# First feed-forward layer: weight prefetch at kernel start, with the up projection's second chunk staged in a spare buffer

A Trainium2 kernel in raw Bass, reviewed for correctness before it was run.

## The reference

~~~python
import math
import jax, jax.numpy as jnp
from jax import lax
import numpy as np
D_MODEL = 1024
BATCH = 1
SEQ = 256
DEPTH = 1
HEAD_DIM = 64
N_HEADS_MOBA = 8
N_HEADS_RWKV = 8
W_MOBA = N_HEADS_MOBA * HEAD_DIM
W_RWKV = N_HEADS_RWKV * HEAD_DIM
MOBA_BLOCK = 256
MOBA_TOPK = 3
Q_CHUNK = 32
NUM_BUCKETS = 32
MAX_DISTANCE = 1024
D_FF = 2816
DECAY_LORA = 64
AAA_LORA = 64
GATE_LORA = 160
RMS_EPS = 1e-6
GN_EPS = HEAD_DIM * 1e-5
IN_COLS = 3 * W_MOBA + 3 * W_RWKV + 2 * D_MODEL
kernel_name = "hybrid_moba_rwkv7_macaron"
def rms_norm(x, g):
    xf = x.astype(jnp.float32)
    y = xf * lax.rsqrt(jnp.mean(xf * xf, axis=-1, keepdims=True) + RMS_EPS)
    return (y * g.astype(jnp.float32)).astype(x.dtype)
def swiglu(h, w_gate, w_up, w_down):
    return (jax.nn.silu(h @ w_gate) * (h @ w_up)) @ w_down
def t5_bucket(dist):
    n = jnp.maximum(dist, 0)
    max_exact = NUM_BUCKETS // 2
    nf = jnp.maximum(n, max_exact).astype(jnp.float32)
    large = max_exact + (jnp.log(nf / max_exact) / math.log(MAX_DISTANCE / max_exact)
                         * (NUM_BUCKETS - max_exact)).astype(jnp.int32)
    large = jnp.minimum(large, NUM_BUCKETS - 1)
    return jnp.where(n < max_exact, n, large)
def shift_seq(z):
    return jnp.pad(z, ((0, 0), (1, 0), (0, 0)))[:, :-1]
def moba_attention(q, k, v, rel_bias):
    B, S, H, D = q.shape
    nb = -(-S // MOBA_BLOCK)
    s_pad = nb * MOBA_BLOCK
    pad = ((0, 0), (0, 0), (0, s_pad - S), (0, 0))
    q = jnp.pad(q.transpose(0, 2, 1, 3), pad)
    k = jnp.pad(k.transpose(0, 2, 1, 3), pad)
    v = jnp.pad(v.transpose(0, 2, 1, 3), pad)
    k_blocks = k.reshape(B, H, nb, MOBA_BLOCK, D)
    v_blocks = v.reshape(B, H, nb, MOBA_BLOCK, D)
    k_mean = jnp.mean(k_blocks.astype(jnp.float32), axis=3)
    topk = min(MOBA_TOPK, max(nb - 1, 1))
    n_chunks = s_pad // Q_CHUNK
    q_chunks = q.reshape(B, H, n_chunks, Q_CHUNK, D).transpose(2, 0, 1, 3, 4)
    bias_t = rel_bias.T
    head_ids = jnp.arange(H)[None, :, None, None, None]
    scale = D ** -0.5
    gather = jax.vmap(jax.vmap(lambda blocks, ix: blocks[ix]))
    key_off = jnp.arange(MOBA_BLOCK)
    def chunk(args):
        q_c, c = args
        start = c * Q_CHUNK
        t = start + jnp.arange(Q_CHUNK)
        blk = start // MOBA_BLOCK
        gate = jnp.einsum('bhqd,bhnd->bhqn', q_c.astype(jnp.float32), k_mean)
        gate = jnp.where(jnp.arange(nb) < blk, gate, -jnp.inf)
        _, idx = lax.top_k(gate, topk)
        valid = idx < blk
        k_sel = gather(k_blocks, idx)
        v_sel = gather(v_blocks, idx)
        kpos_sel = idx[..., None] * MOBA_BLOCK + key_off
        bias_sel = bias_t[head_ids, t5_bucket(t[:, None, None] - kpos_sel)]
        s_sel = (jnp.einsum('bhqd,bhqmkd->bhqmk', q_c, k_sel).astype(jnp.float32) * scale
                 + bias_sel.astype(jnp.float32))
        s_sel = jnp.where(valid[..., None], s_sel, -jnp.inf)
        k_own = lax.dynamic_index_in_dim(k_blocks, blk, axis=2, keepdims=False)
        v_own = lax.dynamic_index_in_dim(v_blocks, blk, axis=2, keepdims=False)
        dist_own = t[:, None] - (blk * MOBA_BLOCK + key_off)[None, :]
        bias_own = bias_t[:, t5_bucket(dist_own)]
        s_own = (jnp.einsum('bhqd,bhkd->bhqk', q_c, k_own).astype(jnp.float32) * scale
                 + bias_own.astype(jnp.float32))
        s_own = jnp.where(dist_own >= 0, s_own, -jnp.inf)
        logits = jnp.concatenate(
            [s_sel.reshape(B, H, Q_CHUNK, topk * MOBA_BLOCK), s_own], axis=-1)
        p = jax.nn.softmax(logits, axis=-1).astype(v.dtype)
        p_sel = p[..., :topk * MOBA_BLOCK].reshape(B, H, Q_CHUNK, topk, MOBA_BLOCK)
        p_own = p[..., topk * MOBA_BLOCK:]
        return (jnp.einsum('bhqmk,bhqmkd->bhqd', p_sel, v_sel)
                + jnp.einsum('bhqk,bhkd->bhqd', p_own, v_own))
    out = lax.map(chunk, (q_chunks, jnp.arange(n_chunks)))
    out = out.transpose(1, 0, 3, 2, 4).reshape(B, s_pad, H, D)[:, :S]
    return out.reshape(B, S, H * D)
def _rwkv_step(state, inp):
    r_t, w_t, k_t, v_t, a_t, b_t = inp
    sa = jnp.einsum('bhvk,bhk->bhv', state, a_t)
    state = (state * w_t[:, :, None, :] + sa[..., None] * b_t[:, :, None, :]
             + v_t[..., None] * k_t[:, :, None, :])
    y = jnp.einsum('bhvk,bhk->bhv', state, r_t)
    return state, y
def rwkv7_time_mix(h, r_p, k_p, v_p, mix_rkv, mix_wag, w_lora_a, w_lora_b, w0,
                   a_lora_a, a_lora_b, a0, g_lora_a, g_lora_b, k_k, k_a, r_k,
                   ln_x_w, ln_x_b):
    B, S, _ = h.shape
    H, N = N_HEADS_RWKV, HEAD_DIM
    r = r_p + (shift_seq(r_p) - r_p) * mix_rkv[0]
    k = k_p + (shift_seq(k_p) - k_p) * mix_rkv[1]
    v = v_p + (shift_seq(v_p) - v_p) * mix_rkv[2]
    dh = shift_seq(h) - h
    xw = h + dh * mix_wag[0]
    xa = h + dh * mix_wag[1]
    xg = h + dh * mix_wag[2]
    w_raw = -jax.nn.softplus(-(w0 + jnp.tanh(xw @ w_lora_a) @ w_lora_b)) - 0.5
    decay = jnp.exp(-jnp.exp(w_raw.astype(jnp.float32)))
    a = jax.nn.sigmoid(a0 + (xa @ a_lora_a) @ a_lora_b)
    g = jax.nn.sigmoid(xg @ g_lora_a) @ g_lora_b
    kk = (k * k_k).reshape(B, S, H, N).astype(jnp.float32)
    kk = kk / jnp.maximum(jnp.linalg.norm(kk, axis=-1, keepdims=True), 1e-12)
    k = k * (1.0 + (a - 1.0) * k_a)
    heads = lambda z: z.reshape(B, S, H, N).astype(jnp.float32)
    r_h, k_h, v_h, a_h, w_h = heads(r), heads(k), heads(v), heads(a), heads(decay)
    tb = lambda z: z.transpose(1, 0, 2, 3)
    state0 = jnp.zeros((B, H, N, N), jnp.float32)
    _, y = lax.scan(_rwkv_step, state0,
                    (tb(r_h), tb(w_h), tb(k_h), tb(v_h), tb(-kk), tb(kk * a_h)))
    y = y.transpose(1, 0, 2, 3)
    mu = jnp.mean(y, axis=-1, keepdims=True)
    var = jnp.mean(jnp.square(y - mu), axis=-1, keepdims=True)
    y = ((y - mu) * lax.rsqrt(var + GN_EPS)).reshape(B, S, H * N)
    y = y * ln_x_w.astype(jnp.float32) + ln_x_b.astype(jnp.float32)
    bonus = jnp.sum(r_h * k_h * r_k.astype(jnp.float32), axis=-1, keepdims=True) * v_h
    y = (y + bonus.reshape(B, S, H * N)).astype(h.dtype)
    return y * g
def _dense(k, shape, fan_in, scale=1.0):
    return jax.random.normal(k, shape, jnp.float32) * (scale * fan_in ** -0.5)
def setup_inputs(seed: int = 0) -> dict:
    key = jax.random.key(seed)
    ks = iter(jax.random.split(key, 48))
    L, D = DEPTH, D_MODEL
    nrm = lambda shape, s: s * jax.random.normal(next(ks), shape, jnp.float32)
    uni = lambda shape, lo, hi: jax.random.uniform(next(ks), shape, jnp.float32, lo, hi)
    return {
        "x": jax.random.normal(next(ks), (BATCH, SEQ, D), jnp.float32),
        "rel_bias": nrm((NUM_BUCKETS, N_HEADS_MOBA), 0.1),
        "norm_ffn1": 1.0 + nrm((L, D), 0.05),
        "ffn1_gate": _dense(next(ks), (L, D, D_FF), D),
        "ffn1_up": _dense(next(ks), (L, D, D_FF), D),
        "ffn1_down": _dense(next(ks), (L, D_FF, D), D_FF),
        "norm_mix": 1.0 + nrm((L, D), 0.05),
        "w_in": _dense(next(ks), (L, D, IN_COLS), D),
        "mix_rkv": uni((L, 3, W_RWKV), 0.0, 1.0),
        "mix_wag": uni((L, 3, D), 0.0, 1.0),
        "w_lora_a": _dense(next(ks), (L, D, DECAY_LORA), D),
        "w_lora_b": _dense(next(ks), (L, DECAY_LORA, W_RWKV), DECAY_LORA, 0.1),
        "w0": uni((L, W_RWKV), -6.5, -1.5),
        "a_lora_a": _dense(next(ks), (L, D, AAA_LORA), D),
        "a_lora_b": _dense(next(ks), (L, AAA_LORA, W_RWKV), AAA_LORA, 0.1),
        "a0": nrm((L, W_RWKV), 0.1),
        "g_lora_a": _dense(next(ks), (L, D, GATE_LORA), D),
        "g_lora_b": _dense(next(ks), (L, GATE_LORA, W_RWKV), GATE_LORA),
        "k_k": 0.85 + nrm((L, W_RWKV), 0.05),
        "k_a": 1.0 + nrm((L, W_RWKV), 0.05),
        "r_k": nrm((L, N_HEADS_RWKV, HEAD_DIM), 0.1),
        "ln_x_w": 1.0 + nrm((L, W_RWKV), 0.05),
        "ln_x_b": nrm((L, W_RWKV), 0.02),
        "proj_a": _dense(next(ks), (L, W_MOBA, D), W_MOBA),
        "proj_b": _dense(next(ks), (L, W_RWKV, D), W_RWKV),
        "w_out": _dense(next(ks), (L, D, D), D),
        "norm_ffn2": 1.0 + nrm((L, D), 0.05),
        "ffn2_gate": _dense(next(ks), (L, D, D_FF), D),
        "ffn2_up": _dense(next(ks), (L, D, D_FF), D),
        "ffn2_down": _dense(next(ks), (L, D_FF, D), D_FF),
        "norm_final": 1.0 + nrm((D,), 0.05),
    }
def reference(x, rel_bias, norm_ffn1, ffn1_gate, ffn1_up, ffn1_down, norm_mix, w_in,
              mix_rkv, mix_wag, w_lora_a, w_lora_b, w0, a_lora_a, a_lora_b, a0,
              g_lora_a, g_lora_b, k_k, k_a, r_k, ln_x_w, ln_x_b, proj_a, proj_b, w_out,
              norm_ffn2, ffn2_gate, ffn2_up, ffn2_down, norm_final):
    B, S, _ = x.shape
    splits = list(np.cumsum([W_MOBA, W_MOBA, W_MOBA, W_RWKV, W_RWKV, W_RWKV, D_MODEL])[:])
    for l in range(DEPTH):
        x = x + 0.5 * swiglu(rms_norm(x, norm_ffn1[l]), ffn1_gate[l], ffn1_up[l], ffn1_down[l])
        h = rms_norm(x, norm_mix[l])
        proj = h @ w_in[l]
        qa, ka, va, rb, kb, vb, ga, gb = jnp.split(proj, splits, axis=-1)
        to_heads = lambda z: z.reshape(B, S, N_HEADS_MOBA, HEAD_DIM)
        y_a = moba_attention(to_heads(qa), to_heads(ka), to_heads(va), rel_bias)
        y_b = rwkv7_time_mix(h, rb, kb, vb, mix_rkv[l], mix_wag[l], w_lora_a[l], w_lora_b[l],
                             w0[l], a_lora_a[l], a_lora_b[l], a0[l], g_lora_a[l],
                             g_lora_b[l], k_k[l], k_a[l], r_k[l], ln_x_w[l], ln_x_b[l])
        merged = jax.nn.sigmoid(ga) * (y_a @ proj_a[l]) + jax.nn.sigmoid(gb) * (y_b @ proj_b[l])
        x = x + merged @ w_out[l]
        x = x + 0.5 * swiglu(rms_norm(x, norm_ffn2[l]), ffn2_gate[l], ffn2_up[l], ffn2_down[l])
    return rms_norm(x, norm_final)
_drawn_inputs = setup_inputs
def setup_inputs(seed=0):
    import zlib
    import numpy as np
    out = dict(_drawn_inputs(seed))
    spreads = {}
    factors = {'rel_bias': 6.669,
     'w_lora_a': 8.0,
     'w_lora_b': 8.0,
     'a_lora_a': 4.762,
     'a_lora_b': 4.783,
     'a0': 4.563,
     'k_k': 5.559,
     'k_a': 3.994,
     'ln_x_w': 4.118,
     'ln_x_b': 8.0,
     'norm_ffn2': 2.935}
    for name, (base, spread) in spreads.items():
        noise = np.random.default_rng([zlib.crc32(name.encode()), seed]).standard_normal(out[name].shape)
        drawn = base * np.exp(spread * noise) if base else spread * noise
        out[name] = __import__('jax').numpy.asarray(drawn.astype(out[name].dtype))
    for name, factor in factors.items():
        out[name] = (out[name] * factor).astype(out[name].dtype)
    return out
~~~

## The kernel before

This version passed the check below.

Parts that the change does not touch are left out, as marked.

~~~python
from contextlib import ExitStack
import concourse.bass as bass
from concourse import mybir
import numpy as np
F32 = mybir.dt.float32
F32R = mybir.dt.float32r
ALU = mybir.AluOpType
ACT = mybir.ActivationFunctionType
P = 128
T = 256
D = 1024
KD = D // P
FF = 2816
FT = FF // P
W = 256
H = 8
HD = 64
WM = H * HD
HT = WM // P
C = 64
NCH = T // C
DL, AL, GL = 64, 64, 160
NB, MAXD = 32, 1024
RMS_EPS = 1e-6
GN_EPS = HD * 1e-5
NEG = -1e30
KS = (7, 7, 8)
NDOWN = len(KS) * D // W
EXP_HALF = float(np.exp(-0.5))
N_FFN1 = 0
N_DOWN1 = N_FFN1 + 2 * FF // W
N_RKV = N_DOWN1 + NDOWN
N_QK = N_RKV + 3 * WM // W
N_V = N_QK + 2 * WM // W
N_GATE = N_V + WM // W
N_PROJ = N_GATE + 2 * D // W
N_OUT = N_PROJ + D // W
N_FFN2 = N_OUT + D // W
N_DOWN2 = N_FFN2 + 2 * FF // W
N_ALL = N_DOWN2 + NDOWN
VECS = {}
# ... lines 42 to 45 left out
NVEC = sum(c for _, c in VECS.values())
CONSTS = ("ident", "mean_d", "head_sum", "head_mean")
C_EPS = 2 * P
C_FIRST = C_EPS + 2
CCOL = {name: i * P + (2 if i >= 2 else 0) for i, name in enumerate(CONSTS)}
CHUNK = ("sui", "centre", "low_a", "low_r", "g2", "lev2", "lev4", "lev8", "lev16", "lev32")
KCOL = {name: len(CONSTS) * P + 2 + i * C for i, name in enumerate(CHUNK)}
C_SUI = KCOL["sui"]
C_FOLD = len(CONSTS) * P + 2 + len(CHUNK) * C
C_HOT = C_FOLD + 2 * (GL - P)
C_NEG = C_HOT + 384
C_ALL = C_NEG + 384
# ... lines 58 to 85 left out
SIGNALS = """
# ... lines 87 to 107 left out
def trunk(nc, A, consts, out):
    bias_dram = nc.dram_tensor("bias_rows", (H, 16, 384), F32, kind="Internal").ap()
    with ExitStack() as ctx:
        def sb(name, shape, dt=F32, scope=ctx):
            return scope.enter_context(nc.sbuf_tensor(name, shape, dt))
        sg = {n: ctx.enter_context(nc.semaphore(n)) for n in SIGNALS}
        w_landed = [ctx.enter_context(nc.semaphore(f"w_landed{i}")) for i in range(2)]
        two = [ctx.enter_context(nc.psum_tensor(f"two{i}", [P, 2, 512], F32)) for i in range(4)]
# ... lines 116 to 140 left out
        rstd2 = rstd[:, 0:T].unsqueeze(1).to_broadcast([P, 2, T])
        def v(name, i):
            return vec[:, VECS[name][0] + i:VECS[name][0] + i + 1]
        with ExitStack() as sc:
            h_f = sb("h_f", [P, KD, T], scope=sc)
            sb("pad_f", [P, 48], scope=sc)
            hhi_f = sb("hhi_f", [P, KD, T], F32R, scope=sc)
            hlo_f = sb("hlo_f", [P, KD, T], F32R, scope=sc)
            silu = sb("silu", [P, 2, T], scope=sc)
            prod = sb("prod", [P, 2, T], scope=sc)
            hid_hi = sb("hid_hi_t", [P, FT, T], F32R, scope=sc)
            hid_lo = sb("hid_lo_t", [P, FT, T], F32R, scope=sc)
            out_tok = sb("out_tok", [P, 2, D], scope=sc)
            x_tok = sb("x_tok", [P, 2, D], scope=sc)
            raw2 = out_tok[:].rearrange("p a d -> p (a d)").rearrange("p (c w) -> p c w", c=KD)
            vec_rows = sb("vec_rows", [NVEC, P], scope=sc)
            rel = sb("rel", [NB, H], scope=sc)
            tok = sb("tok", [P, 8], scope=sc)
        with ExitStack() as mix:
            def mb(name, shape, dt=F32, scope=mix):
                return sb(name, shape, dt, scope)
            r = mb("r", [P, HT, T])
            k = mb("k", [P, HT, T])
            vv = mb("v", [P, HT, T])
            dec = mb("dec", [P, HT * NCH, C + 1])
            one = mb("one", [P, HT * NCH, C + 1])
            run = mb("run", [P, HT * NCH, C + 1])
            kkn = mb("kkn", [P, HT, T])
            tmp = mb("tmp", [P, HT, T])
            aa = mb("aa", [P, HT, T])
            AR = mb("AR", [P, 2, HT, T])
# ... lines 172 to 211 left out
            AXX = mb("AXX", [P, 4, 2, HT, C], scope=tokens_scope)
# ... lines 213 to 220 left out
            with ExitStack() as sc:
                NA = mb("NA", [P, 2, 2, HT, C], scope=sc)
                KK = mb("KK", [P, 2, 2, HT, 2 * C], scope=sc)
                G = mb("G", [P, 2, 2, HT, C], scope=sc)
# ... lines 225 to 227 left out
                BR = mb("BR", [P, 2, 2, 2, HT, C], scope=sc)
                RR, bct = BR[:, 0], BR[:, 1]
                kct = mb("kct", [P, 2, 2, HT, C], scope=sc)
                TT = vv[:].rearrange("p j t -> p (j t)").rearrange("p (J j s t) -> p s J j t", s=2, J=2, j=HT)
                TTs = vv[:].rearrange("p j t -> p (j t)").rearrange("p (J j a) -> p J j a", J=2, j=HT)
                IU = kkn[:].rearrange("p j t -> p (j t)").rearrange("p (s J j t) -> p s J j t", s=2, J=2, j=HT)
# ... lines 234 to 243 left out
        NORM_BANKS = (2, 3)
        Y_BANKS = (0, 4)
        PROJ_BANKS = ((6, 7), (0, 1))
        FINAL = ((0, 1), (5, 6))
        X_BANKS = (2, 3, 6, 7)
        yy = r
        GAINS = ("norm_ffn1", "norm_mix", "norm_ffn2", "norm_final")
# ... lines 251 to 260 left out
        FFN = ((0, N_FFN1, N_DOWN1), (1, N_FFN2, N_DOWN2))
        NG = FF // W
# ... lines 263 to 269 left out
        def _(sp):
            def load(n, half, slot, src, kts=KD, first=0):
                if not isinstance(n, int) or n >= 2:
                    sp.wait_ge(sg["lo_ready"], n - 1)
                sp.dma_start(raw[slot][:, first:first + kts], src).then_inc(w_landed[slot], 16)
            xs = A["x"][0].rearrange("(j p) d -> p j d", p=P)
            sp.dma_start(cst[:, 0:C_FIRST], consts[:, 0:C_FIRST]).then_inc(sg["first_in"], 16)
            for half in range(2):
                ds = slice(half * D // 2, (half + 1) * D // 2)
                sp.dma_start(x_tok[:, :, ds], xs[:, :, ds]).then_inc(sg[f"x_in{half}"], 16)
            for f, base, down in FFN:
                if f == 0:
                    sp.dma_start(raw[0][:, 0:2], gate_w[0][:, 0:2, 0:W]).then_inc(w_landed[0], 16)
                    sp.dma_start(raw[0][:, 2:4], gate_w[0][:, 2:4, 0:W]).then_inc(sg["w0_mid"], 16)
                    sp.wait_ge(sg["x_in0"], 16)
                    sp.dma_start(raw[0][:, 4:KD], gate_w[0][:, 4:KD, 0:W]).then_inc(sg["w0_in"], 16)
                    sp.wait_ge(sg["x_in1"], 16)
                    sp.dma_start(raw[1][:, 0:4], up_w[0][:, 0:4, 0:W]).then_inc(sg["w1_in"], 16)
                    sp.wait_ge(w_landed[0], 16)
                    sp.dma_start(raw[1][:, 4:KD], up_w[0][:, 4:KD, 0:W]).then_inc(w_landed[1], 16)
                    sp.dma_start(raw2, gate_w[0][:, :, W:2 * W]).then_inc(w_landed[0], 16)
                    sp.dma_start(cst[:, C_FIRST:C_ALL], consts[:, C_FIRST:C_ALL]).then_inc(sg["const_in"], 16)
                    for name in list(VECS)[1:]:
                        vector_rows(sp, name, sg["vec_in"])
                    sp.dma_start(rel[:], A["rel_bias"]).then_inc(sg["vec_in"], 16)
                    load(3, None, 1, up_w[0][:, :, W:2 * W])
                else:
                    load(base, base // 2, 0, gate_w[f][:, :, 0:W])
                    load(base + 1, base // 2, 1, up_w[f][:, :, 0:W])
                with sp.Fori(1 if f else 2, NG) as i:
                    load(2 * i + base, None, 0, gate_w[f][:, :, bass.ts(i, W)])
                    load(2 * i + base + 1, None, 1, up_w[f][:, :, bass.ts(i, W)])
                with sp.Fori(0, D // W // 2) as jp:
                    for t in range(6):
                        k0 = sum(KS[:t % 3])
                        load(6 * jp + (down + t), None, t % 2,
                             down_w[f][:, k0:k0 + KS[t % 3], bass.ds(jp * (2 * W) + (t // 3) * W, W)], KS[t % 3])
                if f == 0:
                    with sp.Fori(0, 3 * WM // W // 2) as i:
                        for s in range(2):
                            load(2 * i + N_RKV + s, None, s,
                                 w_in[:, :, bass.ds(i * (2 * W) + (3 * WM + s * W), W)])
                    with sp.Fori(0, 3 * WM // W // 2) as i:
                        for s in range(2):
                            load(2 * i + N_QK + s, None, s, w_in[:, :, bass.ds(i * (2 * W) + s * W, W)])
# ... lines 315 to 318 left out
                    for c in range(D // W):
                        s, cols = c % 2, slice(c * W, (c + 1) * W)
                        if c < 2:
                            sp.wait_ge(sg["lo_ready"], N_PROJ + c - 1)
                        else:
                            sp.wait_ge(sg["pa_lo"], c - 1)
                        sp.dma_start(raw[s][:, 0:HT], proj_w[0][:, :, cols]).then_inc(sg[f"pa_in{s}"], 16)
                        if c >= 2:
                            sp.wait_ge(sg["lo_ready"], N_PROJ + c - 1)
                        sp.dma_start(raw[s][:, HT:2 * HT], proj_w[1][:, :, cols]).then_inc(w_landed[s], 16)
                    with sp.Fori(0, D // W // 2) as i:
                        for s in range(2):
# ... lines 331 to 341 left out
        def _(pool):
# ... lines 343 to 435 left out
            def late_lo(n, i):
                slot = n % 2
                pool.wait_ge(sg["late_hi"], i + 1)
                nc.gpsimd.tensor_tensor(wlo[slot][:, 0:4], raw[slot][:, 0:4], whi[slot][:, 0:4].bitcast(F32), ALU.subtract)
                pool.wait_ge(sg["hi_ready"], n + 1)
                nc.gpsimd.tensor_tensor(wlo[slot][:, 4:KD], raw[slot][:, 4:KD], whi[slot][:, 4:KD].bitcast(F32),
                                        ALU.subtract).then_inc(sg["lo_ready"], 1)
            late_lo(N_RKV + 18, 0)
            late_lo(N_RKV + 19, 1)
            for c in range(2):
                pool.wait_ge(sg["late_hi"], 3 + c)
                nc.gpsimd.tensor_tensor(wlo[c][:, 0:4], raw[c][:, 0:4], whi[c][:, 0:4].bitcast(F32), ALU.subtract)\
                    .then_inc(sg["pa_lo"], 1)
                pool.wait_ge(sg["hi_ready"], N_PROJ + c + 1)
                nc.gpsimd.tensor_tensor(wlo[c][:, 4:KD], raw[c][:, 4:KD], whi[c][:, 4:KD].bitcast(F32), ALU.subtract)\
                    .then_inc(sg["lo_ready"], 1)
            squares(2, sg["x_mix"], 1, 1, 3)
            squares(3, sg["x_ffn_odd"], 2 + KD // 2, 1, 3)
            pool.wait_ge(sg["last_sq"], 1)
            pool.wait_ge(sg["sq_sum"], 14)
            nc.gpsimd.tensor_tensor(sqsum[:, 0], sqsum[:, 0], prod[:, 0], ALU.add).then_inc(sg["sq_sum"], 1)
        @block.scalar
        def _(act):
            def hi(n, half, slot, kts=KD):
                act.wait_ge(w_landed[slot], 16 * half)
                if not isinstance(n, int) or n >= 2:
                    act.wait_ge(sg["multiplied"], n - 1)
                nc.scalar.activation(whi[slot][:, 0:kts], raw[slot][:, 0:kts], ACT.Copy).then_inc(sg["hi_ready"], 1)
            def hi_at(n, kts=KD):
                hi(n, landings(n), n % 2, kts)
            def first_hi(n, i):
                if n == 0 and i < 3:
                    act.wait_ge((w_landed[0], sg["w0_mid"], sg["w0_in"])[i], 16)
                elif n == 1 and i % 2 == 0:
                    act.wait_ge(w_landed[1] if i else sg["w1_in"], 16)
                ks_ = slice(2 * i, 2 * i + 2)
                nc.scalar.activation(whi[n][:, ks_], raw[n][:, ks_], ACT.Copy)\
                    .then_inc(sg["hi_ready"] if i == 3 else sg["first_hi"], 1)
            def rms_root(q, cols=slice(0, T)):
                act.wait_ge(sg["mean_sq"], q)
                nc.scalar.activation(rstd[:, cols], bank[4][:, cols], ACT.Sqrt,
                                     bias=cst[:, C_EPS:C_EPS + 1]).then_inc(sg["rms_ready"], 1)
            def h_hi(q, j, dst):
# ... lines 479 to 489 left out
            def lora_part_hi(source, count, cols, src, ks_=slice(0, KD)):
                act.wait_ge(sg["lora_" + source], count)
                nc.scalar.activation(lora_whi[:, ks_, cols], src, ACT.Copy).then_inc(sg["lora_hi"], 1)
            def ffn(f, base, down):
                g0 = NG * f
                def body(i, nexts):
                    at = i - 1 if f == 0 and isinstance(i, int) else 0
                    nexts[0]()
# ... lines 498 to 505 left out
                        lora_part_hi("mix", 20, slice(4 * P + GL - P, 4 * P + 64), m_g[0][:, :, P:GL], slice(0, 4))
                        lora_part_hi("mix", 24, slice(4 * P + GL - P, 4 * P + 64), m_g[1][:, :, P:GL], slice(4, KD))
                    nexts[1]()
                    act.wait_ge(sg["hid_prod"], i + (g0 + 1))
                    nc.scalar.activation(hid_hi[:, bass.ds(i * 2, 2)], prod[:], ACT.Copy).then_inc(sg["hid_hi"], 1)
                    if at == 3:
                        lora_part_hi("sub", 1, slice(0, P), s_wa)
                    elif at == 4:
                        lora_part_hi("mix", 20, slice(3 * P, 4 * P), m_g[0][:, :, 0:P], slice(0, 4))
                    elif at == 5:
                        lora_part_hi("mix", 24, slice(3 * P, 4 * P), m_g[1][:, :, 0:P], slice(4, KD))
                def nexts(i):
                    return [lambda s=s: hi(2 * i + (base + 2 + s), i + (base // 2 + 2), s) for s in range(2)]
                if f == 1:
                    rms_root(2)
                body(0, nexts(0) if f else [lambda: None, nexts(0)[1]])
                if f == 0:
                    act.wait_ge(sg["vecT"], 1)
                    nc.scalar.activation(vec[:, KD:NVEC], bank[5][:, KD:NVEC], ACT.Copy).then_inc(sg["vec_ready"], 1)
                if f == 0:
                    for i in range(1, 8):
                        body(i, nexts(i))
                with act.Fori(1 if f else 8, NG - 1) as i:
                    body(i, nexts(i))
                body(NG - 1, [lambda s=s: hi(down + s, down // 2 + 1, s) for s in range(2)])
                if f == 0:
                    act.wait_ge(sg["vec_ready"], 1)
                for s in range(NDOWN):
                    if s == NDOWN - 1 and f == 0:
                        h_hi(1, 3, hhi_m)
                    if s + 2 < NDOWN:
                        hi(down + s + 2, (down + s + 2) // 2 + 1, s % 2, KS[(s + 2) % 3])
                    elif f == 0:
                        hi(down + s + 2, (down + s + 2) // 2 + 1, s % 2)
                    if s % 3 == 2 and s < NDOWN - 1 and f == 0:
                        h_hi(1, s // 3, hhi_m)
            vector_rows(act, "norm_ffn1", sg["gain1_in"])
            act.wait_ge(sg["x_ffn_odd"], 1)
            nc.scalar.activation(idle[:, 0:1], idle[:, 0:1], ACT.Sqrt)
            act.wait_ge(sg["gain1_ready"], 1)
            for j in range(4):
                h_hi(0, j, hhi_f)
                first_hi(0, j)
            for j in range(4):
                act.wait_ge(sg[f"x_in{j // 2}"], 16)
                nc.scalar.activation(h_f[:, 2 * j:2 * j + 2].rearrange("p m t -> p (m t)"),
                                     x_tok[:, j % 2, j // 2 * (D // 2):(j // 2 + 1) * (D // 2)], ACT.Square,
                                     accum_out=tok[:, j:j + 1]).then_inc(sg["first_norm"], 1)
                if j < 3:
                    first_hi(1, j)
            act.wait_ge(sg["first_norm"], 5)
            nc.scalar.activation(tok[:, 6:8], tok[:, 4:6], ACT.Sqrt, bias=cst[:, C_EPS:C_EPS + 1],
                                 scale=1.0 / D).then_inc(sg["rms_ready"], 1)
            first_hi(1, 3)
            act.wait_ge(w_landed[0], 32)
            act.wait_ge(sg["multiplied"], 1)
            nc.scalar.activation(whi[0][:, 0:4], raw2[:, 0:4], ACT.Copy).then_inc(sg["first_hi"], 1)
            nc.scalar.activation(whi[0][:, 4:KD], raw2[:, 4:KD], ACT.Copy).then_inc(sg["hi_ready"], 1)
            act.wait_ge(sg["first_norm"], 8)
            nc.scalar.activation(rstd[:, 0:T], bank[4][:, 0:T], ACT.Copy).then_inc(sg["first_norm"], 1)
            nc.scalar.activation(idle[:, 0:1], idle[:, 0:1], ACT.Silu)
            ffn(0, N_FFN1, N_DOWN1)
# ... lines 568 to 573 left out
            def by_key(h):
# ... lines 575 to 577 left out
                nc.scalar.activation(pt[:, h % 2], bank[3 if h == H - 1 else 2][:, 0:3 * P],
                                     ACT.Copy).then_inc(sg["pt_ready"], 1)
            def attended_hi(j):
                act.wait_ge(sg["pv_done"], j + 1)
                nc.scalar.activation(yahi[:, j], bank[4][:, 0:T], ACT.Copy).then_inc(sg["ya_hi"], 1)
            n = N_RKV
            rms_root(1, slice(0, T + 2))
# ... lines 585 to 606 left out
            for c in range(2, 6):
                hi_at(n + c + 2)
                if c == 4:
                    act.wait_ge(sg["k_mixed"], 1)
                    for j in range(HT):
                        nc.scalar.activation(kkn[:, j], k[:, j], ACT.Copy, scale=v("k_k", j)).then_inc(sg["kk_sq_in"], 1)
            for c in range(6, 12):
                hi_at(N_RKV + c + 2)
# ... lines 615 to 621 left out
                if c == 9:
                    act.wait_ge(sg["g_done"], 1)
                    for j in range(2):
                        nc.scalar.activation(gg[:, 2 * j:2 * j + 2],
                                             bank[4 + j][:].rearrange("p (m t) -> p m t", m=2),
                                             ACT.Copy).then_inc(sg["g_ready"], 1)
            weights_exp(0)
            weights_exp(1)
            for i in range(1, H + 1):
# ... lines 631 to 639 left out
                if i in (2, 4, 5, 6):
                    k_ = {2: 0, 4: 1, 5: 2, 6: 3}[i]
                    act.wait_ge(sg["flip_done"], k_ + 1)
                    for par in range(2):
                        nc.scalar.activation((vt, AX, bct, kct)[k_][:, par], pairs((3, 5)[par]),
                                             ACT.Copy).then_inc(sg["flip_ready"], 1)
                if i % 2 == 0 and i < H:
                    weights_exp(i)
                    weights_exp(i + 1)
            attended_hi(3)
            def late_hi(n, half):
                if n >= N_PROJ and half == 0:
                    act.wait_ge(sg[f"pa_in{n % 2}"], 16)
                else:
                    act.wait_ge(w_landed[n % 2], 16 * landings(n))
                if half == 0:
                    act.wait_ge(sg["multiplied"], n - 1)
                ks_ = slice(4 * half, 4 * half + 4)
                nc.scalar.activation(whi[n % 2][:, ks_], raw[n % 2][:, ks_],
                                     ACT.Copy).then_inc(sg["hi_ready"] if half else sg["late_hi"], 1)
            def gate_sigmoid(i):
                act.wait_ge(sg["mix_taken"], 13 + i)
# ... lines 662 to 680 left out
            for par in range(2):
                nc.scalar.activation(RR[:, par], pairs(4 + par), ACT.Copy).then_inc(sg["nr_raw"], 1)
            for J in range(2):
                act.wait_ge(sg["kt_done"], J + 1)
                for par in range(2):
                    nc.scalar.activation(KK[:, J, par], bank[2 * J + par].rearrange("p (j t) -> p j t", j=HT),
                                         ACT.Copy).then_inc(sg["kk_raw"], 1)
            for lev in range(5):
                act.wait_ge(sg["t_done"], lev + 1)
                for c in range(2):
                    nc.scalar.activation(G[:, c], pairs(2 + c), ACT.Copy).then_inc(sg["g_ready2"], 1)
                if lev == 0:
                    gate_sigmoid(0)
# ... lines 694 to 701 left out
                act.wait_ge(sg["x_done"], lev + 1)
                nc.scalar.activation((TT if lev < 4 else G)[:, 1], pairs(5), ACT.Copy).then_inc(sg["x_ready_act"], 1)
                if lev == 0:
                    late_hi(N_RKV + 18, 0)
# ... lines 706 to 710 left out
            act.wait_ge(sg["x1_done"], 1)
            nc.scalar.activation(X1[:, 1], pairs(1), ACT.Copy).then_inc(sg["x1_ready_act"], 1)
            late_hi(N_PROJ, 0)
            act.wait_ge(sg["as_done"], 1)
            nc.scalar.activation(ASa[:, 1], solved(1, 0), ACT.Copy).then_inc(sg["as_ready_act"], 1)
            nc.scalar.activation(ASx[:, 1], solved(1, 1), ACT.Copy).then_inc(sg["as_ready_act"], 1)
            late_hi(N_PROJ, 1)
            gate_sigmoid(5)
            act.wait_ge(sg["psi_done"], 1)
            nc.scalar.activation(psi[:, 0], pairs(2), ACT.Copy).then_inc(sg["psi_ready_act"], 1)
            nc.scalar.activation(gs[:, 0, 0:2], cst[:, C_EPS:C_EPS + 2], ACT.Sqrt)
            norm_square(0)
# ... lines 723 to 727 left out
            def normed_hi(J):
                for j in range(0, HT, 2):
                    act.wait_ge(sg["yb_ready"], 2 * J + j // 2 + 1)
                    nc.scalar.activation(ybhi[:, j:j + 2, J * P:(J + 1) * P], kt[:, j:j + 2, J * P:(J + 1) * P],
                                         ACT.Copy).then_inc(sg["yb_hi"], 1)
            def hi_half(c, half):
                if half == 0:
                    act.wait_ge(sg[f"pa_in{c % 2}"], 32)
                    act.wait_ge(sg["proj_a"], c - 1)
                else:
                    act.wait_ge(w_landed[c % 2], 16 * landings(N_PROJ + c))
                    act.wait_ge(sg["multiplied"], N_PROJ + c - 1)
                ks_ = slice(half * HT, (half + 1) * HT)
                nc.scalar.activation(whi[c % 2][:, ks_], raw[c % 2][:, ks_],
                                     ACT.Copy).then_inc(sg["hi_ready"] if half else sg["pa_hi"], 1)
            normed_hi(0)
            hi_half(2, 0)
# ... lines 745 to 748 left out
            for c in range(4):
# ... lines 750 to 753 left out
                act.wait_ge(sg["merged"], c + 1)
                nc.scalar.activation(mhi[:, 2 * c:2 * c + 2], mg[:, 2 * c:2 * c + 2], ACT.Copy).then_inc(sg["m_hi"], 1)
            for c in range(3):
                hi_at(N_OUT + c + 2)
                h_hi(2, c, hhi_f)
            act.wait_ge(w_landed[1], 16 * landings(N_FFN2 + 1))
            act.wait_ge(sg["multiplied"], N_FFN2)
            nc.scalar.activation(whi[1][:, 0:4], raw[1][:, 0:4], ACT.Copy).then_inc(sg["first_hi"], 1)
            h_hi(2, 3, hhi_f)
            nc.scalar.activation(whi[1][:, 4:KD], raw[1][:, 4:KD], ACT.Copy).then_inc(sg["hi_ready"], 1)
            act.wait_ge(sg["sq_sum"], 8)
            nc.scalar.activation(sq[:], x[:, 6:8], ACT.Square).then_inc(sg["sq_one"], 1)
# ... lines 766 to 768 left out
            act.wait_ge(sg["x_ffn_even"], 1 + KD)
            nc.scalar.activation(prod[:, 0], x[:, KD - 2], ACT.Square).then_inc(sg["last_sq"], 1)
            act.wait_ge(sg["x_ffn_odd"], 1 + KD)
            nc.scalar.activation(prod[:, 1], x[:, KD - 1], ACT.Square).then_inc(sg["last_sq"], 1)
            rms_root(3, slice(T, T + 2))
            act.wait_ge(sg["rstd_ready"], 4)
            for g in range(2):
                act.wait_ge(sg["final_T"], g + 1)
                nc.scalar.activation(out_tok[:, 1, g * 512:(g + 1) * 512], bank[FINAL[g][1]][:], ACT.Identity,
                                     scale=rstd[:, T + 1:T + 2]).then_inc(sg["final_copied_act"], 1)
            act.wait_ge(sg["final_copied_act"], 2)
            act.dma_start(out[0].rearrange("(j p) d -> p j d", p=P)[:, 1, D // 2:], out_tok[:, 1, D // 2:]).then_inc(sg["out_stored"], 16)
        @block.vector
        def _(dve):
            chain = [0]
            def link(ins):
                chain[0] += 1
                ins.then_inc(sg["dve_chain"], 1)
                dve.wait_ge(sg["dve_chain"], chain[0])
            def lo(n, slot, kts=KD):
                dve.wait_ge(sg["hi_ready"], n + 1)
                nc.vector.tensor_tensor(wlo[slot][:, 0:kts], raw[slot][:, 0:kts],
                                        whi[slot][:, 0:kts].bitcast(F32), ALU.subtract).then_inc(sg["lo_ready"], 1)
            def first_lo(n, i):
                if i == 3:
                    dve.wait_ge(sg["hi_ready"], n + 1)
                else:
                    dve.wait_ge(sg["first_hi"], 3 * n + i + 1)
                ks_ = slice(2 * i, 2 * i + 2)
                nc.vector.tensor_tensor(wlo[n][:, ks_], raw[n][:, ks_], whi[n][:, ks_].bitcast(F32), ALU.subtract)\
                    .then_inc(sg["lo_ready"] if i == 3 else sg["first_lo"], 1)
            def gained_lo(q, j):
                dve.wait_ge(sg["hhi_ready"], 4 * q + j + 1)
                hh, hl = (hhi_m, hlo_m) if q == 1 else (hhi_f, hlo_f)
                for m in range(2):
                    src = x[:, 2 * j + m] if q else bank[X_BANKS[j]][:, m * T:(m + 1) * T]
                    last = nc.vector.scalar_tensor_tensor(out=hl[:, 2 * j + m], in0=src, scalar=v(GAINS[q], 2 * j + m),
# ... lines 806 to 822 left out
            def ffn(f, base, down, third_lo=None):
                g0 = NG * f
                def body(i, nexts):
                    at = i - 1 if f == 0 and isinstance(i, int) else 0
                    dve.wait_ge(sg["multiplied"], i * 2 + (base + 1))
# ... lines 828 to 851 left out
                    dve.wait_ge(sg["silu_done"], i + (g0 + 1))
                    nc.vector.tensor_tensor(prod[:], silu[:], prod[:], ALU.mult).then_inc(sg["hid_prod"], 1)
                    nexts[1]()
                    dve.wait_ge(sg["hid_hi"], i + (g0 + 1))
                    nc.vector.tensor_tensor(hid_lo[:, bass.ds(i * 2, 2)], prod[:],
                                            hid_hi[:, bass.ds(i * 2, 2)].bitcast(F32),
                                            ALU.subtract).then_inc(sg["hid_lo"], 1)
                    if at == 3:
                        lora_sub(20, s_g[:, 0:4], m_g[0])
                    elif at == 4:
                        lora_sub(24, s_g[:, 4:KD], m_g[1])
                    elif at == 5:
                        lora_part_lo(3, slice(3 * P, 4 * P), m_g[0][:, :, 0:P], slice(0, 4))
                    elif at == 6:
                        lora_part_lo(5, slice(3 * P, 4 * P), m_g[1][:, :, 0:P], slice(4, KD))
                def nexts(i):
                    return [lambda s=s: lo(2 * i + (base + 2 + s), s) for s in range(2)]
                def copies_and_lo():
                    for j in range(2, 4):
                        x_copy(j)
                    nexts(0)[1]()
                    dve.wait_ge(sg["x_loaded"], 4)
                if f == 1:
                    inverse_rms(2)
                body(0, nexts(0) if f else [third_lo, copies_and_lo])
                if f == 0:
                    for i in range(1, 9):
                        body(i, nexts(i))
                        if i == 1:
                            dve.wait_ge(sg["bias_row"], 1)
                            nc.vector.tensor_tensor(bias_sb[:], bank[6][0:H, 0:384], cst[0:H, C_NEG:C_NEG + 384],
                                                    ALU.add).then_inc(sg["bias_row_sb"], 1)
                with dve.Fori(1 if f else 9, NG - 1) as i:
                    body(i, nexts(i))
                body(NG - 1, [lambda s=s: lo(down + s, s) for s in range(2)])
                if f == 0:
# ... lines 888 to 917 left out
            for j in range(3):
                first_lo(1, j)
                if j < 2:
                    x_copy(j)
            dve.wait_ge(sg["first_norm"], 4)
            nc.vector.tensor_tensor(tok[:, 4:6], tok[:, 0:2], tok[:, 2:4], ALU.add).then_inc(sg["first_norm"], 1)
            dve.wait_ge(sg["rms_ready"], 1)
            nc.vector.reciprocal(tok[:, 6:8], tok[:, 6:8]).then_inc(sg["rstd_ready"], 1)
            dve.wait_ge(sg["rstd_ready"], 1)
            for j in range(2):
                nc.vector.tensor_scalar(prod[:, 0, j * P:(j + 1) * P], ident, tok[:, 6 + j:7 + j], float(D),
                                        ALU.mult, ALU.mult).then_inc(sg["first_norm"], 1)
            first_lo(1, 3)
            dve.wait_ge(sg["first_hi"], 7)
            nc.vector.tensor_tensor(wlo[0][:, 0:4], raw2[:, 0:4], whi[0][:, 0:4].bitcast(F32), ALU.subtract)\
                .then_inc(sg["first_lo"], 1)
            def third_lo():
                dve.wait_ge(sg["hi_ready"], 3)
                nc.vector.tensor_tensor(wlo[0][:, 4:KD], raw2[:, 4:KD], whi[0][:, 4:KD].bitcast(F32), ALU.subtract)\
                    .then_inc(sg["lo_ready"], 1)
            dve.wait_ge(sg["first_norm"], 9)
            ffn(0, N_FFN1, N_DOWN1, third_lo)
            inverse_rms(1, slice(0, T + 2))
# ... lines 941 to 1215 left out
            def lo_half(c, half):
                if half == 0:
                    dve.wait_ge(sg["pa_hi"], c - 1)
                else:
                    dve.wait_ge(sg["hi_ready"], N_PROJ + c + 1)
                ks_ = slice(half * HT, (half + 1) * HT)
                nc.vector.tensor_tensor(wlo[c % 2][:, ks_], raw[c % 2][:, ks_], whi[c % 2][:, ks_].bitcast(F32),
                                        ALU.subtract).then_inc(sg["lo_ready"] if half else sg["pa_lo"], 1)
            gated_a(0)
            gated_a(1)
            dve.wait_ge(sg["lo_ready"], N_PROJ + 2)
            lo_half(2, 0)
            lo_half(3, 0)
# ... lines 1229 to 1257 left out
            gained_lo(2, 3)
            dve.wait_ge(sg["hi_ready"], N_FFN2 + 2)
            nc.vector.tensor_tensor(wlo[1][:, 4:KD], raw[1][:, 4:KD], whi[1][:, 4:KD].bitcast(F32), ALU.subtract)\
                .then_inc(sg["lo_ready"], 1)
            dve.wait_ge(sg["sq_sum"], 8)
            dve.wait_ge(sg["sq_one"], 6)
# ... lines 1264 to 1273 left out
        def _(pe):
            mm = nc.tensor.matmul
            def part(dst, lhsT, rhs, start=False):
                return mm(dst, lhsT, rhs, start=start, stop=True, skip_group_check=True)
            def three(dst, slot, k_, cols, xh, xl, start, stop):
                mm(dst, whi[slot][:, k_, cols], xl, start=start, stop=False)
                mm(dst, wlo[slot][:, k_, cols], xh, start=False, stop=False)
                return mm(dst, whi[slot][:, k_, cols], xh, start=False, stop=stop)
            def mean_square(q):
# ... lines 1283 to 1287 left out
                last.then_inc(sg["mean_sq"], 1)
            def columns(dst, slot, hh, hl, q=None, ks=range(KD)):
                for m in range(2):
                    if q is not None and m == 1:
# ... lines 1292 to 1297 left out
                return last
            def late_pair(dst, slot, hh, hl, signal, first):
                for ks in (range(KD - 2), range(KD - 2, KD)):
                    for m in range(2):
# ... lines 1302 to 1309 left out
            def first_chunk(n):
                s = n % 2
                for pair in range(4):
                    pe.wait_ge(sg["hlo_ready"], pair + 1)
                    if pair == (2 if n == 2 else 3):
                        pe.wait_ge(sg["lo_ready"], n + 1)
                    elif pair < 3:
                        pe.wait_ge(sg["first_lo"], 7 if n == 2 else 3 * n + pair + 1)
                    if n == 2 and pair == 0:
                        pe.wait_ge(sg["gate_taken"], 1)
                    if n == 1 and pair == 3:
                        pe.wait_ge(sg["first_norm"], 7)
                        for j in range(2):
                            last = part(bank[4][:, j * P:(j + 1) * P], mat("mean_d"), prod[:, 0, j * P:(j + 1) * P], j == 0)
                        last.then_inc(sg["first_norm"], 1)
                    for m in range(2):
                        for c in (2 * pair, 2 * pair + 1):
# ... lines 1327 to 1331 left out
            def ffn(f, base, down, q):
                g0 = NG * f
                def chunk(i, s, q_=None):
                    pe.wait_ge(sg["lo_ready"], 2 * i + (base + 1 + s))
                    if not isinstance(i, int) or i + g0 > 0:
                        pe.wait_ge((sg["gate_taken"], sg["up_taken"])[s], i + g0)
# ... lines 1338 to 1350 left out
                else:
                    pe.wait_ge(sg["lo_ready"], base + 1)
                    pe.wait_ge(sg["gate_taken"], g0)
                    late_pair(bank[0], 0, hhi_f, hlo_f, "hlo_ready", 4 * q + 1).then_inc(sg["multiplied"], 1)
                    pe.wait_ge(sg["lo_ready"], base + 2)
                    pe.wait_ge(sg["up_taken"], g0)
                    for m in range(2):
# ... lines 1358 to 1366 left out
                with pe.Fori(0, D // W // 2) as jp:
                    for t in range(6):
                        part_, s, half = t % 3, t % 2, t // 3
                        k0 = sum(KS[:part_])
                        pe.wait_ge(sg["lo_ready"], 6 * jp + (down + t + 1))
                        pe.wait_ge(sg["hid_lo"], g0 + (k0 + KS[part_] + 1) // 2)
                        for m in range(2):
# ... lines 1374 to 1400 left out
            def product(c, s, q=None):
                pe.wait_ge(sg["lo_ready"], N_RKV + c + 1)
                if not isinstance(c, int) or c >= 2:
                    pe.wait_ge(sg["mix_taken"], c - 1)
# ... lines 1405 to 1819 left out
_INS = ("x", "rel_bias", "norm_ffn1", "ffn1_gate", "ffn1_up", "ffn1_down", "norm_mix", "w_in", "mix_rkv",
# ... lines 1821 to 1823 left out
def kernel(**inputs):
# ... lines 1825 to 1828 left out
    for name in _INS:
        a = np.ascontiguousarray(inputs[name])
        arrays[f"in_{name}"] = a
        args[name] = nc.dram_tensor(f"in_{name}", a.shape, mybir.dt.from_np(a.dtype), kind="ExternalInput").ap()
    arrays["in_consts"] = shape_constants()
    consts = nc.dram_tensor("in_consts", (P, C_ALL), F32, kind="ExternalInput").ap()
    out = nc.dram_tensor("out_x", (1, T, D), F32, kind="ExternalOutput").ap()
# ... lines 1836 to 1839 left out
~~~

## The change

The change lets the weight stream run further ahead while the first chunks of the first feed-forward layer are still being split into high and low parts. The second up chunk lands in `h_f`, renamed `raw3`, so it no longer waits for `raw[1]` to drain. The third gate and up chunks are loaded into `raw[0]` and `raw[1]` as soon as chunks 0 and 1 have been split, and the steady load loop starts one trip later. To free `h_f`, the sum-of-squares pass on ScalarE sends its unused elementwise result to `prod`.

~~~diff
--- before.py
+++ after.py
@@ -152,8 +152,9 @@
             hid_lo = sb("hid_lo_t", [P, FT, T], F32R, scope=sc)
             out_tok = sb("out_tok", [P, 2, D], scope=sc)
             x_tok = sb("x_tok", [P, 2, D], scope=sc)
             raw2 = out_tok[:].rearrange("p a d -> p (a d)").rearrange("p (c w) -> p c w", c=KD)
+            raw3 = h_f
             vec_rows = sb("vec_rows", [NVEC, P], scope=sc)
             rel = sb("rel", [NB, H], scope=sc)
             tok = sb("tok", [P, 8], scope=sc)
         with ExitStack() as mix:
@@ -287,17 +288,24 @@
                     sp.dma_start(raw[1][:, 0:4], up_w[0][:, 0:4, 0:W]).then_inc(sg["w1_in"], 16)
                     sp.wait_ge(w_landed[0], 16)
                     sp.dma_start(raw[1][:, 4:KD], up_w[0][:, 4:KD, 0:W]).then_inc(w_landed[1], 16)
                     sp.dma_start(raw2, gate_w[0][:, :, W:2 * W]).then_inc(w_landed[0], 16)
+                    sp.wait_ge(w_landed[1], 16)
+                    sp.dma_start(raw3[:], up_w[0][:, :, W:2 * W]).then_inc(w_landed[1], 16)
+                    sp.wait_ge(sg["lo_ready"], 1)
+                    sp.wait_ge(w_landed[0], 32)
+                    sp.dma_start(raw[0][:], gate_w[0][:, :, 2 * W:3 * W]).then_inc(w_landed[0], 16)
                     sp.dma_start(cst[:, C_FIRST:C_ALL], consts[:, C_FIRST:C_ALL]).then_inc(sg["const_in"], 16)
                     for name in list(VECS)[1:]:
                         vector_rows(sp, name, sg["vec_in"])
                     sp.dma_start(rel[:], A["rel_bias"]).then_inc(sg["vec_in"], 16)
-                    load(3, None, 1, up_w[0][:, :, W:2 * W])
+                    sp.wait_ge(sg["lo_ready"], 2)
+                    sp.wait_ge(w_landed[1], 32)
+                    sp.dma_start(raw[1][:], up_w[0][:, :, 2 * W:3 * W]).then_inc(w_landed[1], 16)
                 else:
                     load(base, base // 2, 0, gate_w[f][:, :, 0:W])
                     load(base + 1, base // 2, 1, up_w[f][:, :, 0:W])
-                with sp.Fori(1 if f else 2, NG) as i:
+                with sp.Fori(1 if f else 3, NG) as i:
                     load(2 * i + base, None, 0, gate_w[f][:, :, bass.ts(i, W)])
                     load(2 * i + base + 1, None, 1, up_w[f][:, :, bass.ts(i, W)])
                 with sp.Fori(0, D // W // 2) as jp:
                     for t in range(6):
@@ -455,13 +463,14 @@
             pool.wait_ge(sg["sq_sum"], 14)
             nc.gpsimd.tensor_tensor(sqsum[:, 0], sqsum[:, 0], prod[:, 0], ALU.add).then_inc(sg["sq_sum"], 1)
         @block.scalar
         def _(act):
-            def hi(n, half, slot, kts=KD):
+            def hi(n, half, slot, kts=KD, src=None):
                 act.wait_ge(w_landed[slot], 16 * half)
                 if not isinstance(n, int) or n >= 2:
                     act.wait_ge(sg["multiplied"], n - 1)
-                nc.scalar.activation(whi[slot][:, 0:kts], raw[slot][:, 0:kts], ACT.Copy).then_inc(sg["hi_ready"], 1)
+                src = raw[slot] if src is None else src
+                nc.scalar.activation(whi[slot][:, 0:kts], src[:, 0:kts], ACT.Copy).then_inc(sg["hi_ready"], 1)
             def hi_at(n, kts=KD):
                 hi(n, landings(n), n % 2, kts)
             def first_hi(n, i):
                 if n == 0 and i < 3:
@@ -517,9 +526,9 @@
                 def nexts(i):
                     return [lambda s=s: hi(2 * i + (base + 2 + s), i + (base // 2 + 2), s) for s in range(2)]
                 if f == 1:
                     rms_root(2)
-                body(0, nexts(0) if f else [lambda: None, nexts(0)[1]])
+                body(0, nexts(0) if f else [lambda: None, lambda: hi(3, 2, 1, src=raw3)])
                 if f == 0:
                     act.wait_ge(sg["vecT"], 1)
                     nc.scalar.activation(vec[:, KD:NVEC], bank[5][:, KD:NVEC], ACT.Copy).then_inc(sg["vec_ready"], 1)
                 if f == 0:
@@ -547,9 +556,11 @@
                 h_hi(0, j, hhi_f)
                 first_hi(0, j)
             for j in range(4):
                 act.wait_ge(sg[f"x_in{j // 2}"], 16)
-                nc.scalar.activation(h_f[:, 2 * j:2 * j + 2].rearrange("p m t -> p (m t)"),
+                if j:
+                    act.wait_ge(sg["first_norm"], j)
+                nc.scalar.activation(prod[:].rearrange("p m t -> p (m t)"),
                                      x_tok[:, j % 2, j // 2 * (D // 2):(j // 2 + 1) * (D // 2)], ACT.Square,
                                      accum_out=tok[:, j:j + 1]).then_inc(sg["first_norm"], 1)
                 if j < 3:
                     first_hi(1, j)
@@ -784,11 +795,12 @@
             def link(ins):
                 chain[0] += 1
                 ins.then_inc(sg["dve_chain"], 1)
                 dve.wait_ge(sg["dve_chain"], chain[0])
-            def lo(n, slot, kts=KD):
+            def lo(n, slot, kts=KD, src=None):
                 dve.wait_ge(sg["hi_ready"], n + 1)
-                nc.vector.tensor_tensor(wlo[slot][:, 0:kts], raw[slot][:, 0:kts],
+                src = raw[slot] if src is None else src
+                nc.vector.tensor_tensor(wlo[slot][:, 0:kts], src[:, 0:kts],
                                         whi[slot][:, 0:kts].bitcast(F32), ALU.subtract).then_inc(sg["lo_ready"], 1)
             def first_lo(n, i):
                 if i == 3:
                     dve.wait_ge(sg["hi_ready"], n + 1)
@@ -868,9 +880,9 @@
                     return [lambda s=s: lo(2 * i + (base + 2 + s), s) for s in range(2)]
                 def copies_and_lo():
                     for j in range(2, 4):
                         x_copy(j)
-                    nexts(0)[1]()
+                    lo(3, 1, src=raw3)
                     dve.wait_ge(sg["x_loaded"], 4)
                 if f == 1:
                     inverse_rms(2)
                 body(0, nexts(0) if f else [third_lo, copies_and_lo])
~~~

## The check

The check is the build for the chip, then a run in the instruction-level simulator with its race detector on. The run must end, and the outputs must be finite and agree with the reference within bounds. The ways it can end:

A. it passes
B. a data race: two accesses to the same memory (SBUF, PSUM or DRAM) that nothing orders, a PSUM bank conflict among them
C. a semaphore race: a wait that different increments can meet, or an increment or clear that is not ordered with a wait and can change what the wait sees
D. deadlock or hang: instructions wait on each other for ever, whether the build finds the cycle, the simulator stops, or the run times out
E. NaN or inf turns up in an output or on the way
F. wrong values: finite, but they differ from the reference by more than the check allows
G. a read of memory that was never written or still holds another tile's data, or an access out of bounds
H. the build refuses the kernel: no space, an operand or instruction that the hardware rules do not allow, or a check of the builder such as low-precision accumulation
I. the chip stops the program with an error

## The review, before the run

Number the chunks n = 0, 1, 2, and so on, with gate even and up odd. Chunk 2 stays in `raw2`, chunk 3 moves to `raw3`, and chunks 4 and 5 go to `raw[0]` and `raw[1]`.

**`w_landed` counts.**
- Slot 0 receives chunk 0's first piece (16), `raw2` (32), chunk 4 (48), then chunk 6 (64).
- Slot 1 receives chunk 1's second half (16), `raw3` (32), chunk 5 (48).
- The readers agree. `raw2` waits for 32, `hi(3, 2, 1, src=raw3)` waits for 32, and `nexts(1)` passes half = 3, so it waits for 48.
- The totals match the old ones, so later `landings(n)` values hold.

**Two DMAs in flight on one semaphore.** Each new load first waits for the preceding count: `w_landed[1]` 16 before `raw3`, `w_landed[0]` 32 before chunk 4, and `w_landed[1]` 32 before chunk 5. Chunk 6 waits for `lo_ready` 5, which implies that chunk 4 reached 48. Chunk 7 waits for 6, which implies the same for chunk 5. No partial count can satisfy another chunk's wait.

**Reuse of `raw[0]` and `raw[1]`.** Chunk 4 overwrites `raw[0]` after `lo_ready` 1. `first_lo(0, 3)` gives that increment and itself waits for `hi_ready` 1, so the ScalarE and VectorE reads of all four pieces precede it. Chunk 5 uses `lo_ready` 2 in the same way. PE reads only `whi` and `wlo`. Their overwrite is still held by `multiplied >= n - 1` in `hi`, and `lo` follows `hi_ready`.

**Loop range.** `Fori(3, NG)` starts with n = 6 and columns 3W. Columns 2W:3W were loaded by hand for n = 4 and 5. No chunk is skipped or loaded twice. The second layer still starts at 1.

**`raw3` / `h_f`.**
- The shape [P, 8, 256] equals a weight chunk, and the DMA writes all of it.
- The readers of chunk 3 there are `hi(3)` after the landing and `lo(3)` after `hi_ready` 4.
- The squares no longer write it.
- By allocation order, `r` and `k` occupy the same bytes. They are written only in the mix, long after chunk 3 is consumed, and the old Square writes already needed that ordering.
- The risk is a hidden alias, such as LoRA staging (`s_wa`, `s_g`, `m_g`). The visible code names `h_f` only at its definition and in the squares.

**`prod` as discard output.**
- The flattened [P, 512] output matches the input's 512 columns.
- Four squares now overwrite the same bytes. `act.wait_ge(sg["first_norm"], j)` orders each after its predecessor. Only those squares increment `first_norm` up to 4, since VectorE's fifth increment waits for 4, so the wait cannot be met wrongly.
- VectorE writes `prod[:, 0, ...]` after waiting for `first_norm` 4 and then `rms_ready`.
- PE reads it at `first_norm` 7. `body(0)` reuses it only after 9, which follows PE's 8.
- The accumulators in `tok` are unaffected.

**Deadlock: the place that deserves the least trust.** SP now waits for `lo_ready` 1 before it issues the remaining constants, the vectors and `rel`. Those used to go out without waiting for compute.
- A cycle needs chunk 0's split to depend on `const_in` or `vec_in`.
- The split needs chunk 0, x, `norm_ffn1` and the leading constants. The gain comes through ScalarE's own queue with `gain1_in`.
- `C_FIRST` = 258 covers `ident`, `mean_d` and epsilon, all of which arrive with `first_in`.
- `vecT` is awaited only after ScalarE's `body(0)`, and `bias_row` only after VectorE's `body(1)`.
- `lo_ready` 2 needs x statistics and chunk 1. Neither needs a later SP load, and neither needs a PE chunk product.
- Some early VectorE, Pool and PE lines are not shown. A wait on `const_in` there, ahead of work that chunk 0's split needs, would close a cycle, but nothing visible suggests one.

**Numerics and legality.** The high/low split is the same arithmetic on the same values. Both VectorE inputs start at partition 0. No tensor is added, so space is unchanged. `raw3[:, 0:kts]` slices like `raw[slot]`.

A 0.86, B 0.05, C 0.01, D 0.04, E 0.01, F 0.01, G 0.01, H 0.01, I 0.00
Forecast: A

## The result

The version passed the check. It also gave the right result on a Trainium2 chip.

## An earlier try

An earlier version of this change failed with a data race:

~~~text
RaceCondition: Single-core race (core 0)
WRITE(prod) without proper synchronization with prior op WRITE(prod) which is Activation instruction #15, but this WRITE is only synchronized with Activation instructions through #0.
Prior Instruction I-549 : ACT Activation wait:S[x_in0]>=16 out=[dt.float32@prod_set:[[512, 128], [1, 512]], dt.float32@tok_set:[[8, 128], [1, 1]]] in=[dt.float32@x_tok_set:[[2048, 128], [1, 512]], 0, 1, 0] func=ActivationFunctionType.Square  update:S[first_norm]++1
Current Instruction I-553 : ACT Activation wait:S[x_in0]>=16 out=[dt.float32@prod_set:[[512, 128], [1, 512]], dt.float32@tok_set+1:[[8, 128], [1, 1]]] in=[dt.float32@x_tok_set+1024:[[2048, 128], [1, 512]], 0, 1, 0] func=ActivationFunctionType.Square  update:S[first_norm]++1
~~~

From that version to this one:

~~~diff
--- before.py
+++ after.py
@@ -551,18 +551,20 @@
             vector_rows(act, "norm_ffn1", sg["gain1_in"])
             act.wait_ge(sg["x_ffn_odd"], 1)
             nc.scalar.activation(idle[:, 0:1], idle[:, 0:1], ACT.Sqrt)
             act.wait_ge(sg["gain1_ready"], 1)
             for j in range(4):
                 h_hi(0, j, hhi_f)
                 first_hi(0, j)
             for j in range(4):
                 act.wait_ge(sg[f"x_in{j // 2}"], 16)
+                if j:
+                    act.wait_ge(sg["first_norm"], j)
                 nc.scalar.activation(prod[:].rearrange("p m t -> p (m t)"),
                                      x_tok[:, j % 2, j // 2 * (D // 2):(j // 2 + 1) * (D // 2)], ACT.Square,
                                      accum_out=tok[:, j:j + 1]).then_inc(sg["first_norm"], 1)
                 if j < 3:
                     first_hi(1, j)
             act.wait_ge(sg["first_norm"], 5)
             nc.scalar.activation(tok[:, 6:8], tok[:, 4:6], ACT.Sqrt, bias=cst[:, C_EPS:C_EPS + 1],
                                  scale=1.0 / D).then_inc(sg["rms_ready"], 1)
             first_hi(1, 3)
~~~

## Which parts matter

Each of these was run through the same check:

- the change without its part at lines 291 to 295 (from `sp.dma_start(cst[:, C_FIRST:C_ALL], consts[:, C_FIRST:C_ALL]).then_inc`) of the kernel before: read memory that it had not written, or went out of bounds ("RuntimeError: Attempt to read data for sbuf tensor h_f (id: 20) accessed memory that's uninitialized")
- the change without its part at lines 463 to 463 (from `nc.scalar.activation(whi[slot][:, 0:kts], raw[slot][:, 0:kts], ACT.Cop`) of the kernel before: failed with a data race ("RaceCondition: Single-core race (core 0) / WRITE(w_raw1) without proper synchronization with prior op READ(w_raw1) which is Activation instruction #29, but this WRITE is only synchronized with Activation instructions through #23. The current op is SDMA packets on HWDGE queue of SP (qSPDynamicHW) engines 0,1,2,3,4,5,6,7,8,9,10,11,12,13,14,15 (#25 on engine 0). / Prior Instruction I-578 : ACT Activation wait:S[multiplied]>=2 out=[dt.float32r@w_hi1_set:[[2048, 128], [1, 2048]]] in=[dt.float32@w_raw1_set:[[2048, 128], [1, 2048]], 0, 1, 0] func=ActivationFunc")
- the change without its part at lines 521 to 551 (from `body(0, nexts(0) if f else [lambda: None, nexts(0)[1]])`) of the kernel before: failed with a data race ("RaceCondition: Single-core race (core 0) / WRITE(h_f) without proper synchronization with prior op WRITE(h_f) which is Activation instruction #15, but this WRITE is only synchronized with Activation instructions through #0. The current op is SDMA packets on HWDGE queue of SP (qSPDynamicHW) engines 0,1,2,3,4,5,6,7,8,9,10,11,12,13,14,15 (#9 on engine 0). / Prior Instruction I-549 : ACT Activation wait:S[x_in0]>=16 out=[dt.float32@h_f_set:[[2048, 128], [1, 512]], dt.float32@tok_set:[[8, 128], [1, 1]]] in=[dt.float32@x_tok_set:[[2048, 128], [1, 512]], 0, 1, ")

## Why

The change makes three ownership moves. `h_f` becomes the landing buffer `raw3`, the discarded squares move from `h_f` to `prod`, and chunks 4 and 5 are loaded by hand into `raw[0]` and `raw[1]`. Number gate chunks even and up chunks odd.

**Squares into `prod`.** In the kernel before, the four squares wrote four disjoint slices, `h_f[:, 2 * j:2 * j + 2]`, so no two of them touched the same bytes. Now all four write the whole of `prod`. The passing version orders them with

`if j:`
`act.wait_ge(sg["first_norm"], j)`

Square j raises `first_norm` on completion, so square j + 1 starts after it. Until the count is 4, only these squares raise it, because VectorE's fifth increment follows its own wait for 4.

The earlier try lacked exactly this wait. It was stopped with `WRITE(prod) without proper synchronization with prior op WRITE(prod)`. Both writers were ScalarE instructions, so the check did not accept one engine's program order as ordering. It applied this even though only `accum_out=tok[:, j:j + 1]` is wanted.

The next writer of `prod` is VectorE's scaled `ident`. It follows `first_norm` 4 in VectorE's queue, so all four squares are done.

**`h_f` as `raw3`.** The wait just before the load is `sp.wait_ge(w_landed[1], 16)`, and it and the earlier waits shown in SP's queue are all for DMA counts. No compute engine holds it back, so an earlier access to `h_f` by a compute engine would not be ordered before it. The run without lines 521 to 551 put the squares back on `h_f` and also took `src=raw3` off ScalarE's call for chunk 3, and the check stopped at `WRITE(h_f) without proper synchronization`, with the load against a Square.

The run without lines 291 to 295 also drops the loads of chunks 4 and 5 and sends chunk 3 back to `raw[1]`. It never fills `raw3`, and a redirected reader then met uninitialised `h_f`. With the squares moved, the `raw3` load is the one writer of that buffer shown before those readers.

**`raw[1]` and chunk 5.** Chunk 5 is loaded after `sp.wait_ge(sg["lo_ready"], 2)`, which of the reads of `raw[1]` covers those of chunk 1 and no later ones. No later read needs covering here because `hi(3, 2, 1, src=raw3)` and `lo(3, 1, src=raw3)` take chunk 3 from elsewhere. With line 463 left as it was, `hi` accepts `src` but still reads `raw[1]`. The SP write then raced with that activation, which waits for `S[multiplied]>=2`, that is n - 1 for n = 3. The earlier reload depends on the redirected source.

**Counts.** Slot 0 lands at 16, 32, 48 for the first piece of chunk 0 and for chunks 2 and 4. Slot 1 lands at 16, 32, 48 for the second half of chunk 1 and for chunks 3 and 5. `hi(3, 2, ...)` waits for 32 and `nexts(1)` for 48. In the first layer the loop `Fori(1 if f else 3, NG)` then begins with chunk 6.

**Not settled.** No run dropped the SP landing waits, the new loop start, or VectorE's `src=raw3` on its own, and none put the squares back on `h_f` with everything else kept. The pass shows that the wait on `lo_ready` 1 ahead of the constants closes no cycle. Nothing shown measures whether the earlier loads save time. Whether the earlier try would have given wrong values is open too: not run.

## On a chip

This version gave the right result on a Trainium2 chip, but one right result does not show that every order of DMA completions was met. The Trainium skill's page "DMA: Bandwidth & Descriptors" reports that two DMAs in flight on one semaphore can satisfy a wait early; for chunks 2 to 5 the code closes that with the waits for 16 and 32 on `w_landed`. Whether the overlapping squares of the earlier try do harm on silicon rests on nothing shown.

## The review in hindsight

The forecast of A was right. The deciding step was the paragraph on `prod`: it noticed that "Four squares now overwrite the same bytes" and closed that with `act.wait_ge(sg["first_norm"], j)`, then showed that no other increment can meet the wait. The earlier try confirms that this was a place where the change could fail.

The review named deadlock as the place that deserved the least trust, though its numbers put a data race (0.05) just above it (0.04). Every run shown that failed, each of them an altered version, did so on buffer ownership: three races and one uninitialised read. That does not make the caution about deadlock wrong, since some early lines were not shown. The review listed the readers of chunk 3 and the squares as former writers of `h_f` correctly, but did not say that the `raw3` load waits on no compute engine at all, which is why a leftover square on `h_f` races at once.

## What to carry to other kernels

When a discarded output moves from disjoint slices to one shared scratch buffer, look for a wait or an explicit drain between consecutive writers, even when both are on ScalarE and even if nobody reads the values. When a staging buffer is redirected, check load, every reader and every former writer as one set: here, leaving out the new loads gave an uninitialised read, leaving out ScalarE's new source gave a race, and leaving out the moved squares together with ScalarE's new call gave another. For a load that waits only on other DMAs, look for any earlier access to its destination by a compute engine that nothing orders before it. Where DMAs share a semaphore and some wait names less than their total, check that each DMA which that wait does not count is issued only after a wait that implies the full count it names.
